# A change to a kernel

A Trainium2 kernel in raw Bass. Each change is traced through the code before it is run; then its result is given, and at the end why.

## The inputs

From the reference program:

~~~python
D_MODEL = 1024
BATCH = 1
SEQ = 256
DEPTH = 1
CHUNK = 64
SSM_INNER = 1024
SSM_HEAD_DIM = 64
SSM_HEADS = SSM_INNER // SSM_HEAD_DIM
SSM_GROUPS = 2
SSM_STATE = 128
SSM_CONV = 4
SSM_CONV_DIM = SSM_INNER + 2 * SSM_GROUPS * SSM_STATE
LRU_WIDTH = 1024
LRU_BLOCKS = 16
LRU_BLOCK = LRU_WIDTH // LRU_BLOCKS
LRU_CONV = 4
LRU_C = 8.0
FFN_DIM = 3072
FFN_CONV = 3
N_BRANCHES = 2
RMS_EPS = 1e-6
IN_SPLITS = (
    SSM_INNER,
    SSM_INNER + SSM_CONV_DIM,
    SSM_INNER + SSM_CONV_DIM + SSM_HEADS,
    SSM_INNER + SSM_CONV_DIM + SSM_HEADS + LRU_WIDTH,
    SSM_INNER + SSM_CONV_DIM + SSM_HEADS + 2 * LRU_WIDTH,
)
N_IN = SSM_INNER + SSM_CONV_DIM + SSM_HEADS + 2 * LRU_WIDTH + N_BRANCHES * D_MODEL
N_BRANCH = 4
BRANCH_W = D_MODEL // 2
DN_HEADS = 4
DN_DK = BRANCH_W // DN_HEADS
DN_DV = BRANCH_W // DN_HEADS
DN_CHUNK = 64
CONV_W = 4
GM_GROUPS = 4
GM_CH = BRANCH_W // GM_GROUPS
GM_CHUNK = 128
SW_HEADS = 8
SW_KV_HEADS = 2
SW_HD = BRANCH_W // SW_HEADS
def setup_inputs(seed=0):
    out = dict(first_inputs(seed))
    for name, value in second_inputs(seed + 1).items():
        if name != "x":
            out[name + "_2"] = value
    return out
def setup_inputs(seed=0):
    import zlib
    import numpy as np
    out = dict(_drawn_inputs(seed))
    spreads = {}
    factors = {'lru_br': 27.634,
     'lru_bi': 8.0,
     'gate_b': 7.344,
     'ffn_conv_b': 2.719,
     'norm_mem_2': 8.0,
     'gm_norm_2': 15.675,
     'sinks_2': 42.408,
     'a_log_2': 4.158,
     'dt_bias_2': 3.186,
     'dn_norm_2': 8.0,
     'spatial_b_2': 8.0}
    for name, (base, spread) in spreads.items():
        noise = np.random.default_rng([zlib.crc32(name.encode()), seed]).standard_normal(out[name].shape)
        drawn = base * np.exp(spread * noise) if base else spread * noise
        out[name] = __import__('jax').numpy.asarray(drawn.astype(out[name].dtype))
    for name, factor in factors.items():
        out[name] = (out[name] * factor).astype(out[name].dtype)
    return out
~~~

## The kernel

This version passes the check below. Parts that the changes do not touch are left out, as marked.

~~~python
from contextlib import ExitStack
import numpy as np
import concourse.bass as bass
from concourse import mybir
F = mybir.dt.float32
R = mybir.dt.float32r
BF = mybir.dt.bfloat16
I32 = mybir.dt.int32
ALU = mybir.AluOpType
ACT = mybir.ActivationFunctionType
AX = mybir.AxisListType
MUL, ADD, SUB, MAX, MIN = ALU.mult, ALU.add, ALU.subtract, ALU.max, ALU.min
P = 128
T = 256
# ... lines 15 to 45 left out
        for half in range(2):
# ... lines 47 to 76 left out
        for kind, half in STEPS[at]:
# ... lines 78 to 83 left out
        for half in range(2):
# ... lines 85 to 132 left out
class Tally:
    def __init__(self, sem):
        self.sem, self.n, self.at = sem, 0, {}
    def now(self, *event):
        self.n += 1
        self.at[event] = self.n
        return self.sem, 1
    def of(self, *event):
        return self.sem, self.at.get(event, 1) if Tally.counting else self.at[event]
    def also(self, *event):
        self.at[event] = self.n
    def last(self):
# ... lines 145 to 155 left out
FIRST, LAST = {}, {}
for _q, (_c, _u) in enumerate(UNITS):
    FIRST.setdefault(STREAM[_c][0], _q)
    LAST[STREAM[_c][0]] = _q
NR, NS = 5, 4
RAW_CHUNKS = {"xbc4": 0, "xbc5": 1, "xbc0": 2}
MIDDLE = [name for name, _, _ in STREAM[[s[0] for s in STREAM].index("dnq0"):[s[0] for s in STREAM].index("gt3_0_0")]]
class Walk:
    def __init__(self, split):
        self.split, self.q, self.split_to, self.t, self.lanes = split, 0, 0, 0, []
    def unit(self, ahead=NS - 1):
# ... lines 167 to 170 left out
    def ahead(self, q):
        while self.split_to <= q:
            if self.split_to != SPARE:
                self.split(self.split_to)
            self.split_to += 1
    def four(self, ticks):
        us = [self.unit(3 - j) for j in range(4)]
# ... lines 178 to 187 left out
    def until(self, t):
        while self.t < t:
            yield
# ... lines 191 to 245 left out
    before, had = {}, {}
    for name, b in bank.items():
        before[name] = had.get(b)
        had[b] = name
    return bank, before
BANK, BEFORE = bank_table()
# ... lines 252 to 274 left out
def build_program(nc, first, gates, ws, par, con, masks, bd, rows, swt, xin, xtok, min_, post, decay, gates2, out):
    ctx = ExitStack()
    with ctx:
# ... lines 278 to 285 left out
        PB = [ctx.enter_context(nc.psum_tensor(f"bank{i}", [P, 512], F)) for i in range(8)]
# ... lines 287 to 320 left out
        HX = sb("hx", [P, 2, 8, T], R)
        Hh, Hl = HX[:, 0, :, :], HX[:, 1, :, :]
        SM = sb("sm", [P, 394])
# ... lines 324 to 334 left out
        ROWR = ar(20, T)
        RAWX = (ar(21, 2, T), ar(23, 2, T), ar(12, 2, T))
# ... lines 337 to 381 left out
        U, S = ar(4, 2, 4, 128), ar(78, 4, 128)
        M2 = (ar(40, 2, 512), ar(48, 2, 512))
        GTH = (ar(27, 2, 512), ar(31, 2, 512))
# ... lines 385 to 395 left out
        dtc = cols_dt[:, 0:2, :]
        dtt = [SM[:, i:i + 32].rearrange("p (a b) -> p a b", a=2) for i in (160, 192, 224)]
# ... lines 398 to 406 left out
        def half(bank, j):
            return PB[bank][:, T * j:T * j + T]
        def two(bank):
            return PB[bank][:, :].rearrange("p (k t) -> p k t", k=2)
# ... lines 411 to 425 left out
        hi, lo, unit = tally("split_hi"), tally("split_lo"), tally("unit")
        a_xw, d_xw = tally("xw_hi"), tally("xw_lo")
        a_sq, d_add, p_norm, d_rs = tally("norm_square"), tally("norm_add"), tally("norm_sum"), tally("norm_rsqrt")
        d_f, a_hh, d_hl, g_hl = tally("normed"), tally("h_hi"), tally("h_lo"), tally("h_lo2")
        a_ev, d_ev = tally("evac_act"), tally("evac_dve")
        a_cv, d_cv, a_silu = tally("conv_first"), tally("conv_taps"), tally("conv_silu")
        d_const, a_const, g_const = tally("const_dve"), tally("const_act"), tally("const_pool")
        p_dt, a_dt, d_dt = tally("dt_pe"), tally("dt_act"), tally("dt_dve")
# ... lines 434 to 448 left out
        p_tok, d_acc, p_m2, a_m2 = tally("tokens_done"), tally("acc"), tally("merged2_turned"), tally("merged2_hi")
# ... lines 450 to 546 left out
        def pe_program(e):
            walk = Walk(lambda q: None)
            def mm(o, l, r, st=True, sp=True):
                return e.matmul(o, l, r, start=st, stop=sp, skip_group_check=True)
            def tr(o, i):
                return e.transpose(o, i, ident[0:i.shape[0], 0:i.shape[0]])
            def weights(q, a):
                return [w.rearrange("p (a b) -> p a b", a=a) for w in (high(q), low(q))]
            def high_ready(q):
                e.wait_ge(*hi.of(q))
            def low_ready(q):
                e.wait_ge(*lo.of(q))
            def bank_free(name):
                if BEFORE[name] is not None:
                    e.wait_ge(*evacuated(BEFORE[name]))
            def chunk(name, xh, xl, beside=()):
                b, n = BANK[name], LAST[name] - FIRST[name] + 1
                for j in range(n):
                    q = walk.unit()
                    wh, wl = weights(q, 8)
# ... lines 567 to 582 left out
                    for k in range(8):
# ... lines 584 to 588 left out
                        mm(half(b, j), wh[:, k, :], xl[:, k, :], False, False)
                    low_ready(q)
                    for k in range(8):
                        m = mm(half(b, j), wl[:, k, :], xh[:, k, :], False, k == 7)
                    m.then_inc(*unit.now(q))
                    walk.tick()
            def chunk_by_units(name, xh, xl, high_of, low_of):
                b = BANK[name]
                for j in range(2):
                    q = walk.unit(NS - 1 - j)
                    wh, wl = weights(q, 8)
                    high_ready(q)
                    if j == 0:
                        bank_free(name)
                    for k in range(8):
# ... lines 604 to 616 stand in the diff
                    q = walk.unit()
                    wh, wl = weights(q, 8)
                    high_ready(q)
                    bank_free((name, j))
                    b = BANK[name, j]
                    for k in range(8):
                        if k == 6:
                            walk.mid()
                        mm(two(b), wh[:, k, :], HX[:, :, k, :], k == 0, False)
                    low_ready(q)
                    for k in range(8):
                        m = mm(half(b, 1), wl[:, k, :], Hh[:, k, :], False, k == 7)
                    m.then_inc(*unit.now(q))
                    walk.tick()
            def chunk_by_k(name, xh, xl, high_of, low_of):
# ... lines 632 to 650 left out
            def turned(name, u, k0, xh, xl, first, last, tokens=(0, 1)):
                wh, wl = weights(u, 2)
                for tt in tokens:
                    if first:
                        bank_free((pair(name), tt))
                    o, sl = PB[BANK[pair(name), tt]][:, :], slice(128 * tt, 128 * tt + 128)
                    for kk in range(2):
                        mm(o, xh[:, k0 + kk, sl], wh[:, kk, :], first and kk == 0, False)
                        mm(o, xl[:, k0 + kk, sl], wh[:, kk, :], False, False)
                    if tt == tokens[0]:
                        low_ready(u)
                    for kk in range(2):
                        m = mm(o, xh[:, k0 + kk, sl], wl[:, kk, :], False, last and kk == 1)
                    if tt == 0 and last and len(tokens) == 2:
                        m.then_inc(*p_tok.now(name))
                    if tt == 0 and len(tokens) == 2:
                        walk.mid()
                return m
            def out_project(names, tag, xh, xl, ready, ticks):
                for n, name in enumerate(names[:2]):
                    for j in range(2):
# ... lines 672 to 674 left out
                        turned(name, u, 2 * j, xh, xl, j == 0, False).then_inc(*unit.now(u))
                    if n == 0:
                        yield
                us = walk.four(ticks)
                for tt in range(2):
                    for i, u in enumerate(us):
# ... lines 681 to 686 left out
                        elif i % 2 == 1:
                            m.then_inc(*p_tok.now(tag, 0, i // 2))
                yield
            def turn_tile(tt):
                e.wait_ge(*a_ns.of("scaled", "pre2", tt, 0))
                e.wait_ge(*d_ns.of("scaled", "pre2", tt, 1))
                if tt == 0:
                    for b in (0, 3):
                        bank_free(("turn", "pre2", b))
                for k in range(8):
                    m = tr(PB[TILE_BANK[tt][k // 4]][:, 128 * (k % 4):128 * (k % 4) + 128], XS[:, tt, 128 * k:128 * k + 128])
                m.then_inc(*p_ht.now("pre2", tt))
            def turn_rows(tag, tt):
                def turn():
                    e.wait_ge(*a_ns.of("scaled", tag, tt, 0))
                    e.wait_ge(*d_ns.of("scaled", tag, tt, 1))
# ... lines 703 to 734 left out
            def norm_spread(tag, bank):
                e.wait_ge(*d_rs.of(tag))
                spread(bank, 0, 0, True).then_inc(*p_norm.now(tag, "row"))
            def ssd_lane():
                yield from walk.until(3)
                e.wait_ge(*a_dt.of("raw"))
# ... lines 741 to 747 stand in the diff
                mm(PB[6][:, 32:48], INCL[:, :], adt[:, 0, :])
                mm(PB[6][:, 48:64], ones, adt[:, 0, :], True, False)
                mm(PB[6][:, 48:64], INCL[:, :], adt[:, 1, :], False, True)
                mm(PB[6][0:16, 64:192], adt[:, 0, :], INCL[:, :])
                mm(PB[6][0:16, 192:320], adt[:, 0, :], ones, True, False)
                mm(PB[6][0:16, 192:320], adt[:, 1, :], INCL[:, :], False, True).then_inc(*p_dt.now("cols"))
                for g in range(2):
# ... lines 755 to 757 left out
                    e.wait_ge(*(d_ssd.of("cb", 0) if g else d_ev.of("xbc0")))
# ... lines 759 to 768 left out
                def y_pair(t):
# ... lines 770 to 775 left out
                    else:
                        e.wait_ge(*d_dt.of("cols"))
# ... lines 778 to 1065 left out
            for i in range(4):
                if i % 2 == 0:
                    q = walk.unit()
                wh, wl = weights(q, 4)
# ... lines 1070 to 1132 left out
            def down_rows(u, j, tt):
                wh, wl = weights(u, 2)
# ... lines 1135 to 1141 left out
                for c in range(2):
                    m = mm(os[c], Fh(j)[:, sl], wl[:, c, :], False, j == 23)
                    if j == 23 and c == 0:
                        m.then_inc(*p_tok.now("fpost", tt, 0))
# ... lines 1146 to 1150 left out
            for j in range(24):
# ... lines 1152 to 1155 left out
                else:
                    chunk(f"fu{j}", Hh, Hl)
                if j % 2 == 1 and 3 <= j < 23:
                    down((j - 3) // 2)
            us = walk.four(3)
            for tt, i in ((0, 0), (0, 1), (1, 0), (0, 2), (0, 3), (1, 1), (1, 2), (1, 3)):
                if tt == 0:
                    high_ready(us[i])
                    e.wait_ge(*(d_fp.of("low") if i == 3 else g_fl.of(20 + i)))
                m = down_rows(us[i], 20 + i, tt)
                if tt == 1:
                    m.then_inc(*unit.now(us[i]))
                elif i == 3:
                    m.then_inc(*p_tok.now("fpost", 0, 1))
            for i in range(2):
                for j in range(2):
# ... lines 1172 to 1206 stand in the diff
                mm(PB[6][0:16, 0:T], BAS[:, k, :], Hh[:, k, :], k == 0, False)
                m = mm(PB[6][0:8, 0:T], BAS[:, k, 0:8], Hl[:, k, :], False, k == 7)
            m.then_inc(*p_rw.now("ba"))
            for i in range(6):
                chunk(f"dnq{i}", Hh, Hl)
            def rows_of_tokens(name):
                for i in range(2):
                    for j in range(2):
                        u = walk.unit()
                        high_ready(u)
                        turned(f"{name}{i}", u, 4 * i + 2 * j, Hh, Hl, i == 0 and j == 0, i == 1 and j == 1).then_inc(*unit.now(u))
                        walk.tick()
            rows_of_tokens("vv")
            for name in ("xmq0", "xmq1", "swq0", "swq1", "swkv", "xmz0", "xmz1"):
                chunk(name, Hh, Hl)
# ... lines 1222 to 1224 left out
            for at, n in enumerate(ORDER):
                yh, yl = BRB[at % 2]
                for kind, hf in STEPS[at]:
# ... lines 1228 to 1236 left out
                    for j in range(2 if kind == "up" else 0):
# ... lines 1238 to 1244 left out
                        turned(f"up{n}_{hf}", u, 2 * j, yh, yl, j == 0, j == 1).then_inc(*unit.now(u))
# ... lines 1246 to 1250 left out
        def act_program(e):
# ... lines 1252 to 1264 left out
            def chunk_done(name):
                e.wait_ge(*unit.of(LAST[name]))
            def conv_first(name, tiles, w, nt, taps, bias):
                for src, o, i in tiles:
                    if bias is None:
                        m = act(o, src, ACT.Copy, scale=pc(w, (taps - 1) * nt + i))
                    else:
                        m = act(o, src, ACT.Identity, scale=pc(w, (taps - 1) * nt + i), bias=pc(bias, i))
# ... lines 1273 to 1278 stand in the diff
                e.wait_ge(*ready)
                e.activation(o, src, ACT.Square, scale=1.0 / 32, accum_out=row_stats(kind, tt)[0][:, c:c + 1]).then_inc(*a_ns.now(tag, tt, c))
            def post_squares(tag, tt, c):
                squares(tag, 0, tt, c, PB[POST_BANK[tag][tt][c]][:, :], XS[:, tt, halves(c)], post_done(tag, tt, c))
            def x_squares(post, pre, tt, c):
                squares(pre, 1, tt, c, XT[:, tt, halves(c)], XS[:, tt, halves(c)], d_ns.of("x", post, tt, c))
            def root(tag, kind, tt):
                s, o, r, t, h, b = row_stats(kind, tt)
                e.wait_ge(*d_ns.of(tag, tt, "b"))
                e.wait_ge(*a_ns.of(tag, tt, 1))
                act(r, s[:, 1:2], ACT.Sqrt, bias=b).then_inc(*a_ns.now(tag, tt, "root"))
            def sqrt_table():
                act(SM[:, 392:393], ones[:, 0:1], ACT.Sqrt)
            def scaled(tag, tt):
                e.wait_ge(*d_ns.of(tag, tt, "rs"))
                act(XS[:, tt, halves(0)], XT[:, tt, halves(0)], ACT.Copy, scale=row_stats(1, tt)[1]).then_inc(*a_ns.now("scaled", tag, tt, 0))
            def tile_parts(tt, ks):
                for k in ks:
                    act(Hh[:, k, 128 * tt:128 * tt + 128], PB[TILE_BANK[tt][k // 4]][:, 128 * (k % 4):128 * (k % 4) + 128], ACT.Copy,
                        scale=pc("pre2", k)).then_inc(*a_hh.now("pre2", tt, k))
            def second_norm(q):
                post, pre = "fpost", "pre2"
                walk.ahead(q)
                post_squares(post, 0, 0)
                post_squares(post, 0, 1)
                root(post, 0, 0)
                walk.ahead(q + 2)
                post_squares(post, 1, 0)
                x_squares(post, pre, 0, 0)
                post_squares(post, 1, 1)
                root(post, 0, 1)
# ... lines 1310 to 1328 stand in the diff
                e.wait_ge(*unit.of(SPARE))
                act(BAS[:, :, 0:8], BAW, ACT.Copy).then_inc(*a_rw.now("w"))
            def token_norm(post, pre, q, between):
                kept, last, ready = 4, "mk1", q + 5
                post_squares(post, 0, 0)
                post_squares(post, 0, 1)
                root(post, 0, 0)
                walk.ahead(q + 1)
# ... lines 1337 to 1339 left out
                root(post, 0, 1)
                x_squares(post, pre, 0, 1)
                root(pre, 1, 0)
                walk.ahead(q + 2)
# ... lines 1344 to 1352 left out
                for k in range(8):
                    if k == kept:
                        chunk_done(last)
                    act(Hh[:, k, :], half(TURN_BANK[pre][k // 2], k % 2), ACT.Copy, scale=pc(pre, k)).then_inc(*a_hh.now(pre, k))
            def conv_lane():
                for i, t in T_SILU.items():
                    yield from walk.until(t)
                    e.wait_ge(*d_cv.of(f"xbc{i}"))
                    x2 = XBC[:, 2 * i:2 * i + 2, :]
                    act(x2, x2, ACT.Silu).then_inc(*a_silu.now(i))
                for j in range(24):
# ... lines 1364 to 1369 left out
                    if j >= 8:
                        e.wait_ge(*unit.of(LAST[f"fd{(j - 8) // 2}"]))
                    elif j == 0:
                        chunk_done("wo1_1")
# ... lines 1374 to 1382 left out
            def mem_evac(name, o, i):
                chunk_done(name)
                act(o[:, 2 * i:2 * i + 2, :], two(BANK[name]), ACT.Copy).then_inc(*a_ev.now(name))
            def ssd_lane():
# ... lines 1387 to 1393 stand in the diff
                for h in range(16):
                    yield from walk.until(T_HEAD + h)
                    e.wait_ge(*d_ssd.of("seg", h))
                    act(DEC[h % 8], DEC[h % 8], ACT.Exp).then_inc(*a_ssd.now("exp", h))
                for t in range(4):
                    yield from walk.until(46 + t)
                    sl = slice(2 * t, 2 * t + 2)
# ... lines 1401 to 1403 left out
            def lru_lane():
                yield from walk.until(19)
                e.wait_ge(*d_lru.of("abs"))
                act(lam[:, 1, :], lam[:, 1, :], ACT.Exp, scale=-1.0).then_inc(*a_lru.now("exp"))
                tr, ti = SC0, SC1
                for k in range(8):
                    yield from walk.until(T_LRU[k])
                    e.wait_ge(*p_lru.of(k))
                    if k == 0:
                        e.wait_ge(*d_hl.of("mix", 6))
# ... lines 1414 to 1425 left out
                act(XC[:, :, :], XC[:, :, :], ACT.Sqrt, scale=0.25).then_inc(*a_lru.now("root"))
# ... lines 1427 to 1437 left out
            def rows_lane():
# ... lines 1439 to 1447 left out
                act(bat[0], bat[0], ACT.Exp, scale=-1.0).then_inc(*a_rw.now("exp"))
# ... lines 1449 to 1453 left out
                e.wait_ge(*p_rw.of("rows"))
                act(r12, PB[6][0:12, 32:288], ACT.Copy).then_inc(*a_rw.now("rows"))
# ... lines 1456 to 1515 left out
            def gm_xm_lane():
# ... lines 1517 to 1531 left out
                for gp in range(2):
                    yield from walk.until(196 + 2 * gp)
                    e.wait_ge(*p_gm.of("t", gp))
                    act(BRB[1][0][:, 2 * gp:2 * gp + 2, :], two(7), ACT.Copy).then_inc(*a_br.now(1, gp))
# ... lines 1536 to 1548 left out
            e.wait_ge(*d_const.of("one"))
            act(SM[:, 392:393], SM[:, 392:393], ACT.Sqrt)
            e.wait_ge(s_first, 16)
            act(DTS[:, :, 0:16], DTX, ACT.Copy).then_inc(*a_dt.now("w"))
# ... lines 1553 to 1567 left out
            act(NW[:, 2, 0:2], NW[:, 1, 0:2], ACT.Sqrt).then_inc(*a_sq.now("mix", "root"))
# ... lines 1569 to 1574 left out
            def gates(i):
                walk.cols(f"g{i}", i == 0)
                chunk_done(f"g{i}")
                if i == 0:
                    e.wait_ge(*d_const.of("hb"))
                if i == 7:
                    e.wait_ge(*g_const.of("masks"))
                for j in range(2):
                    k = 2 * i + j
                    m = act(GG[:, k, :], half(BANK[f"g{i}"], j), ACT.Tanh, bias=hgb[:, k:k + 1], scale=0.5)
                m.then_inc(*a_ev.now(f"g{i}"))
            def xbc_first(i):
                name = f"xbc{i}"
                if name in RAW_CHUNKS:
                    e.wait_ge(*d_ev.of(name))
                    src = [RAWX[RAW_CHUNKS[name]][:, j, :] for j in range(2)]
                else:
# ... lines 1592 to 1602 stand in the diff
                xbc_first(i - 1)
                walk.cols(f"xbc{i}")
            for i in range(4):
                name = f"lx{i}"
# ... lines 1607 to 1609 left out
                chunk_done(name)
                conv_first(name, [(half(BANK[name], j), XC[:, 2 * i + j, :], 2 * i + j) for j in range(2)], "lcw", 8, 4, "lcb")
                walk.cols(f"z{i}")
                chunk_done(f"z{i}")
                act(ZS[:, 2 * i:2 * i + 2, :], two(BANK[f"z{i}"]), ACT.Tanh, scale=0.5).then_inc(*a_ev.now("tanh", f"z{i}"))
            for i in range(4):
                walk.cols(f"ly{i}")
                chunk_done(f"ly{i}")
                act(LY[:, 2 * i:2 * i + 2, :], two(BANK[f"ly{i}"]), ACT.Copy).then_inc(*a_ev.now(f"ly{i}"))
# ... lines 1619 to 1632 left out
            for i in range(4):
                walk.cols(f"ps{i}")
                e.wait_ge(*d_ev.of("sum", f"ps{i}"))
# ... lines 1636 to 1650 left out
            for j in range(24):
                name = f"fu{j}"
                walk.cols(name, j == 0)
                e.wait_ge(*(d_ev.of(name) if name in APART else unit.of(LAST[name])))
# ... lines 1655 to 1780 left out
        def dve_program(e):
# ... lines 1782 to 1790 left out
            def tt(o, a, b, op):
                return e.tensor_tensor(o, a, b, op)
# ... lines 1793 to 1799 left out
            def chunk_done(name):
                e.wait_ge(*unit.of(LAST[name]))
# ... lines 1802 to 1822 left out
            def newton(tag, rows3, n):
# ... lines 1824 to 1829 left out
                ts(v, v, -0.5, MUL).then_inc(*d_rs.now(tag, "half"))
                e.wait_ge(*d_rs.last())
                for r in range(3):
# ... lines 1833 to 1843 left out
                    else:
                        tt(t, o, o, MUL).then_inc(*d_rs.now(tag, "oo", r))
                        e.wait_ge(*d_rs.last())
                        tt(t, t, v, MUL).then_inc(*d_rs.now(tag, "t", r))
                        e.wait_ge(*d_rs.last())
                        stt(o, t, 1.5, o, ADD, MUL).then_inc(*(d_rs.now(tag) if r == 2 else d_rs.now(tag, "o", r)))
                        if r < 2:
                            e.wait_ge(*d_rs.last())
            def h_parts(tag, f, x, w, bank, between):
                e.wait_ge(*p_norm.of(tag, "row"))
                for k in range(9):
# ... lines 1855 to 1858 left out
                    if k % 2:
                        q = k - 1
                        e.wait_ge(*a_hh.of(tag, q))
                        tt(Hl[:, q, :], f[:, q, :], Hh[:, q, :].bitcast(F), SUB).then_inc(*d_hl.now(tag, q))
# ... lines 1863 to 1866 left out
            def row_rsqrt(tag, kind, tt):
                s, o, r, t, h, b = row_stats(kind, tt)
                e.wait_ge(*d_ns.of(tag, tt, "b"))
                e.wait_ge(*a_ns.of(tag, tt, 1))
                ts(h, s[:, 1:2], b, ADD, -0.5, MUL).then_inc(*d_ns.now(tag, tt, "half"))
                e.wait_ge(*a_ns.of(tag, tt, "root"))
                e.reciprocal(o, r).then_inc(*d_ns.now(tag, tt, "guess"))
                e.wait_ge(*d_ns.last())
                ts(t, o, o, MUL, h, MUL).then_inc(*d_ns.now(tag, tt, "t"))
                e.wait_ge(*d_ns.last())
                ts(o, t, 1.5, ADD, o, MUL).then_inc(*d_ns.now(tag, tt, "rs"))
                e.wait_ge(*d_ns.last())
# ... lines 1879 to 1884 left out
            def post_added(tag, tt):
                for c in range(2):
                    x = XT[:, tt, halves(c)]
                    e.wait_ge(*d_ns.of("weighted", tag, tt, c))
                    if (tag, tt, c) == ("post2", 1, 1):
                        for name, sl in ((("first",), slice(512, 768)), ((), slice(768, 1024))):
                            stt(XT[:, 1, sl], OT[:, 1, sl], row_stats(0, 1)[1], XT[:, 1, sl], MUL,
                                ADD).then_inc(*d_ns.now("x", tag, 1, 1, *name))
                        continue
                    stt(x, OT[:, tt, halves(c)], row_stats(0, tt)[1], x, MUL, ADD).then_inc(*d_ns.now("x", tag, tt, c))
            def scaled(tag, tt):
# ... lines 1896 to 1902 stand in the diff
            def second_norm(q):
                post, pre = "fpost", "pre2"
                walk.ahead(q)
                row_bias(post, 0, 0)
                weighted(post, 0, 0)
                weighted(post, 0, 1)
                row_rsqrt(post, 0, 0)
                post_added(post, 0)
                walk.ahead(q + 2)
                row_bias(post, 0, 1)
                weighted(post, 1, 0)
# ... lines 1914 to 1931 stand in the diff
                tt_(BAS[:, :, 8:16], BAW, BAS[:, :, 0:8].bitcast(F), SUB).then_inc(*d_rw.now("w"))
            def token_norm(post, pre, q):
                row_bias(post, 0, 0)
                weighted(post, 0, 0)
                weighted(post, 0, 1)
                row_rsqrt(post, 0, 0)
                post_added(post, 0)
                walk.ahead(q + 1)
# ... lines 1940 to 1943 left out
                row_rsqrt(post, 0, 1)
# ... lines 1945 to 1952 left out
                for k in range(8):
                    e.wait_ge(*a_hh.of(pre, k | 1))
                    stt(Hl[:, k, :], half(TURN_BANK[pre][k // 2], k % 2), pc(pre, k), Hh[:, k, :].bitcast(F), MUL, SUB).then_inc(*d_hl.now(pre, k))
            def softplus(done, t, x, o, tmp, exp):
                a, z, p = tmp
                ts(a, x, -1.0, MUL).then_inc(*done.now("neg"))
                e.wait_ge(*done.last())
                tt(a, a, x, MAX).then_inc(*done.now("abs"))
                yield from walk.until(t + 1)
                e.wait_ge(*exp)
                ts(z, a, 2.0, ADD).then_inc(*done.now("z"))
                e.wait_ge(*done.last())
                e.reciprocal(z, z).then_inc(*done.now("rz"))
                e.wait_ge(*done.last())
                tt(a, a, z, MUL).then_inc(*done.now("s"))
                e.wait_ge(*done.last())
                tt(z, a, a, MUL).then_inc(*done.now("s2"))
                e.wait_ge(*done.last())
                ts(p, z, 1.0 / 15, MUL).then_inc(*done.now("p", 15))
                yield from walk.until(t + 2)
                for c in (13, 11, 9, 7, 5, 3):
                    e.wait_ge(*done.last())
                    stt(p, p, 1.0 / c, z, ADD, MUL).then_inc(*done.now("p", c))
                e.wait_ge(*done.last())
                stt(p, p, 1.0, a, ADD, MUL).then_inc(*done.now("log"))
                ts(z, x, 0.0, MAX).then_inc(*done.now("relu"))
                e.wait_ge(*done.last())
                stt(o, p, 2.0, z, MUL, ADD).then_inc(*done.now("softplus"))
                e.wait_ge(*done.last())
            def ffn_lane():
# ... lines 1983 to 1988 left out
                    tt(FF[:, j % 2, :], FC[:, 2 * (j % 2), :], FC[:, 2 * (j % 2) + 1, :], MUL).then_inc(*d_fp.now(j))
                yield from walk.until(T_FU[23] + 2)
                e.wait_ge(*a_fh.of(23))
# ... lines 1992 to 2009 stand in the diff
                for g in range(2):
                    yield from walk.until(14 + g)
                    e.wait_ge(*p_ssd.of("cb", g))
# ... lines 2013 to 2017 left out
                e.wait_ge(*d_dt.of("cols"))
                for (q, hf), t in T_XDT.items():
                    yield from walk.until(t)
                    e.wait_ge(*p_ssd.of("xt", q, hf))
                    tt(XDT[:, hf, 8 * q:8 * q + 8, :], PB[3][:, :].rearrange("p (h e) -> p h e", h=8),
                       cols_dt[:, hf, 8 * q:8 * q + 8].unsqueeze(2).to_broadcast([P, 8, 64]), MUL).then_inc(*d_ssd.now("xdt", q, hf))
# ... lines 2024 to 2036 left out
                for h in range(16):
# ... lines 2038 to 2043 left out
                    e.wait_ge(*a_ssd.of("exp", h))
# ... lines 2045 to 2051 left out
                for t in range(4):
# ... lines 2053 to 2055 left out
                    e.wait_ge(*d_ev.of(f"z{t}"))
# ... lines 2057 to 2130 left out
            def dn_lane():
# ... lines 2132 to 2168 left out
                for p in range(2):
# ... lines 2170 to 2172 left out
                    kk = PB[v_of(f"kk{p}")][:, :].rearrange("p (h f w e) -> p h f w e", h=2, f=2, w=2)
# ... lines 2174 to 2305 left out
            def sw_lane():
# ... lines 2307 to 2311 left out
                for n, (i_, a_) in enumerate(SW_ORDER):
# ... lines 2313 to 2318 left out
                    e.wait_ge(*d_sw.last())
# ... lines 2320 to 2322 left out
                    e.wait_ge(*d_sw.last())
                    e.reciprocal(sm_, sm_).then_inc(*d_sw.now("recip", h))
                    e.wait_ge(*d_sw.last())
# ... lines 2326 to 2331 left out
                    e.wait_ge(*d_ev.of("swz1"))
# ... lines 2333 to 2335 left out
            e.memset(SM[:, 392:393], 1.0).then_inc(*d_const.now("one"))
            e.memset(SC1[:, 0, :], 0.0).then_inc(*d_const.now("warm"))
            e.wait_ge(*a_dt.of("w"))
            tt(DTS[:, :, 16:32], DTX, DTS[:, :, 0:16].bitcast(F), SUB).then_inc(*d_dt.now("w"))
# ... lines 2340 to 2360 left out
            ts(h, v, -0.5, MUL).then_inc(*d_rs.now("mix", "half"))
            e.wait_ge(*a_sq.of("mix", "root"))
            e.reciprocal(o, r).then_inc(*d_rs.now("mix", "guess"))
            e.wait_ge(*d_rs.last())
            tt(t, o, o, MUL).then_inc(*d_rs.now("mix", "oo"))
            e.wait_ge(*d_rs.last())
            tt(t, t, h, MUL).then_inc(*d_rs.now("mix", "t"))
            e.wait_ge(*d_rs.last())
# ... lines 2369 to 2375 left out
            walk.unit()
            e.tensor_copy(ROWR, PB[7][:, 0:T]).then_inc(*d_const.now("row"))
            e.wait_ge(s_par, 16)
            walk.tick()
# ... lines 2380 to 2401 stand in the diff
                name = f"lx{i}"
                walk.cols(name)
                if i == 0:
                    xbc_taps(3)
                taps(name, [(half(BANK[name], j), XC[:, 2 * i + j, :], 2 * i + j) for j in range(2)], "lcw", 8, 4)
# ... lines 2407 to 2409 left out
                stt(z2, z2, 1.0, two(BANK[f"z{i}"]), ADD, MUL).then_inc(*d_ev.now(f"z{i}"))
# ... lines 2411 to 2416 left out
            for i in range(4):
                walk.cols(f"pl{i}")
                if i == 2:
                    for k in range(0, 8, 2):
                        e.wait_ge(*a_ya.of(k))
                        tt(Hl[:, k, :], XBC[:, k, :], Hh[:, k, :].bitcast(F), SUB).then_inc(*d_ya.now(k))
                chunk_done(f"pl{i}")
                e.wait_ge(*a_ev.of(f"g{4 + i}"))
                stt(MP[:, 2 * i:2 * i + 2, :], GG[:, 8 + 2 * i:10 + 2 * i, :], 1.0, two(BANK[f"pl{i}"]), ADD, MUL).then_inc(*d_ev.now(f"pl{i}"))
            def merge(i):
# ... lines 2427 to 2429 left out
                stt(o, GG[:, 2 * i:2 * i + 2, :], 1.0, two(BANK[name]), ADD, MUL).then_inc(*d_ev.now(name))
                e.wait_ge(*d_ev.of(name))
                tt(o, o, MP[:, 2 * i:2 * i + 2, :], ADD).then_inc(*d_ev.now("sum", name))
# ... lines 2433 to 2443 left out
            e.wait_ge(*p_norm.of("mem", "row"))
# ... lines 2445 to 2455 left out
            for j in range(24):
                name = f"fu{j}"
                walk.cols(name, j == 0)
                if name in APART:
                    for i in range(2):
                        e.wait_ge(*unit.of(FIRST[name] + i))
                        m = e.tensor_reduce(FSUM[:, 2 * (j % 2) + i, :], two(BANK[name, i]).rearrange("p w t -> p t w"), AX.X, ADD)
                    m.then_inc(*d_ev.now(name))
# ... lines 2464 to 2498 left out
            for at, n in enumerate(ORDER):
                for kind, hf in STEPS[at]:
# ... lines 2501 to 2516 left out
                    for tk in range(2):
                        src, o, ga = PB[BANK[name, tk]][:, :], M2[hf][:, tk, :], GTH[hf][:, tk, :]
# ... lines 2519 to 2542 left out
            def tt(o, a, b, op):
                return e.tensor_tensor(o, a, b, op)
# ... lines 2545 to 2683 left out
def lay_out(i):
# ... lines 2685 to 2704 left out
    rows = lambda v: tiles(v[0]) if v[0].ndim == 1 else np.concatenate([tiles(r) for r in v[0]], 1)
# ... lines 2706 to 2749 left out
~~~

## The check

Each version is built for the chip and then run in the instruction-level simulator with its race detector on. The run must end, and the outputs must be finite and agree with the reference within bounds. A version can fail by a data race, a semaphore race, a deadlock, NaN or inf, wrong values, a read of memory that it has not written, or a refusal by the build. The simulator fills memory that was never written with NaN and refuses most reads of bytes that still belong to an earlier tile.

## Change 1, to the kernel above

~~~diff
--- before.py
+++ after.py
@@ -604,13 +604,13 @@
                         if j == 0:
                             high_of(k)
                         mm(half(b, j), wh[:, k, :], xh[:, k, :], k == 0, False)
-                    low_ready(q)
-                    for k in range(8):
-                        mm(half(b, j), wl[:, k, :], xh[:, k, :], False, False)
                     for k in range(8):
                         if j == 0:
                             low_of(k)
-                        m = mm(half(b, j), wh[:, k, :], xl[:, k, :], False, k == 7)
+                        mm(half(b, j), wh[:, k, :], xl[:, k, :], False, False)
+                    low_ready(q)
+                    for k in range(8):
+                        m = mm(half(b, j), wl[:, k, :], xh[:, k, :], False, k == 7)
                     m.then_inc(*unit.now(q))
             def chunk_apart(name):
                 for j in range(2):
@@ -741,7 +741,7 @@
                 for hf in range(2):
                     m = mm(PB[6][:, 16 * hf:16 * hf + 16], dtr[:, 128 * hf:128 * hf + 128], cn("fold", 16)[0:32, :])
                 m.then_inc(*p_dt.now("raw"))
-                yield from walk.until(8)
+                yield from walk.until(10)
                 e.wait_ge(s_masks, 16)
                 e.wait_ge(*d_dt.of("adt"))
                 adt = dtt[2]
@@ -1172,35 +1172,66 @@
                     u = walk.unit()
                     high_ready(u)
                     e.wait_ge(*g_mh.of(2, 2 * i + j))
-                    for tt in range(2):
-                        m = turned(f"mk{2 + i}", u, 4 * i + 2 * j, Hh, Hl, i == 0 and j == 0, i == 1 and j == 1, (tt,))
-                        if i == 1 and j == 1 and tt == 0:
-                            m.then_inc(*p_tok.now("mk3"))
-                            turn_tile(0)
+                    if i == 1 and j == 1:
+                        wh, wl = weights(u, 2)
+                        rows = [(PB[BANK["mv", tt]][:, :], slice(128 * tt, 128 * tt + 128)) for tt in range(2)]
+                        for tt, (o, sl) in enumerate(rows):
+                            for k in (6, 7):
+                                mm(o, Hh[:, k, sl], wh[:, k - 6, :], False, False)
+                                mm(o, Hl[:, k, sl], wh[:, k - 6, :], False, False)
+                            if tt == 0:
+                                turn_tile(0)
+                        low_ready(u)
+                        for tt, (o, sl) in enumerate(rows):
+                            for k in (6, 7):
+                                m = mm(o, Hh[:, k, sl], wl[:, k - 6, :], False, k == 7)
+                            if tt == 0:
+                                m.then_inc(*p_tok.now("mk3"))
+                    else:
+                        for tt in range(2):
+                            m = turned(f"mk{2 + i}", u, 4 * i + 2 * j, Hh, Hl, i == 0 and j == 0, False, (tt,))
                     m.then_inc(*unit.now(u))
                     if i == 1:
                         walk.tick()
             turn_tile(1)
             us = walk.four(0)
-            for tt in range(2):
-                o, sl = PB[BANK["vu", tt]][:, :], slice(128 * tt, 128 * tt + 128)
-                bank_free(("vu", tt))
-                for i, u in enumerate(us):
-                    high_ready(u)
-                    e.wait_ge(*a_hh.of("pre2", tt, 2 * i + 1))
-                    for kk in range(2):
-                        mm(o, Hh[:, 2 * i + kk, sl], weights(u, 2)[0][:, kk, :], i == 0 and kk == 0, False)
-                    low_ready(u)
-                    for kk in range(2):
-                        mm(o, Hh[:, 2 * i + kk, sl], weights(u, 2)[1][:, kk, :], False, False)
-                for i, u in enumerate(us):
-                    e.wait_ge(*d_hl.of("pre2", tt, 2 * i + 1))
-                    for kk in range(2):
-                        m = mm(o, Hl[:, 2 * i + kk, sl], weights(u, 2)[0][:, kk, :], False, i == 3 and kk == 1)
-                    if tt == 1:
-                        m.then_inc(*unit.now(u))
-                if tt == 0:
-                    m.then_inc(*p_tok.now("vu1"))
+            vu = [(PB[BANK["vu", tt]][:, :], slice(128 * tt, 128 * tt + 128)) for tt in range(2)]
+            def vu_high(tt, i):
+                high_ready(us[i])
+                e.wait_ge(*a_hh.of("pre2", tt, 2 * i + 1))
+                for kk in range(2):
+                    mm(vu[tt][0], Hh[:, 2 * i + kk, vu[tt][1]], weights(us[i], 2)[0][:, kk, :], i == 0 and kk == 0, False)
+            def vu_low_weights(tt, i, last=False):
+                low_ready(us[i])
+                for kk in range(2):
+                    m = mm(vu[tt][0], Hh[:, 2 * i + kk, vu[tt][1]], weights(us[i], 2)[1][:, kk, :], False, last and kk == 1)
+                return m
+            def vu_low_rows(tt, i, last=False):
+                e.wait_ge(*d_hl.of("pre2", tt, 2 * i + 1))
+                for kk in range(2):
+                    m = mm(vu[tt][0], Hl[:, 2 * i + kk, vu[tt][1]], weights(us[i], 2)[0][:, kk, :], False, last and kk == 1)
+                return m
+            bank_free(("vu", 0))
+            vu_high(0, 0)
+            vu_low_weights(0, 0)
+            vu_high(0, 1)
+            vu_low_rows(0, 0)
+            vu_low_rows(0, 1)
+            vu_low_weights(0, 1)
+            vu_high(0, 2)
+            vu_low_rows(0, 2)
+            vu_high(0, 3)
+            vu_low_rows(0, 3)
+            vu_low_weights(0, 2)
+            bank_free(("vu", 1))
+            vu_high(1, 0)
+            vu_low_weights(0, 3, True).then_inc(*p_tok.now("vu1"))
+            vu_low_weights(1, 0)
+            for i in range(1, 4):
+                vu_high(1, i)
+                vu_low_weights(1, i)
+            for i in range(4):
+                vu_low_rows(1, i, i == 3).then_inc(*unit.now(us[i]))
             e.wait_ge(*d_rw.of("w"))
             e.wait_ge(*a_ev.of("free", "vu", 0))
             for k in range(8):
@@ -1273,6 +1304,8 @@
                 m.then_inc(*a_cv.now(name))
             def h_parts(tag, f):
                 for k in range(8):
+                    if k == 4:
+                        walk.ahead(FIRST["g0"])
                     e.wait_ge(*d_f.of(tag, k))
                     act(Hh[:, k, :], f[:, k, :], ACT.Copy).then_inc(*a_hh.now(tag, k))
             def squares(tag, kind, tt, c, src, o, ready):
@@ -1310,19 +1343,17 @@
                 x_squares(post, pre, 0, 1)
                 root(pre, 1, 0)
                 walk.ahead(q + 3)
+                scaled(pre, 0)
                 x_squares(post, pre, 1, 0)
                 x_squares(post, pre, 1, 1)
+                root(pre, 1, 1)
                 walk.ahead(q + 4)
-                scaled(pre, 0)
-                root(pre, 1, 1)
-                walk.ahead(q + 5)
                 scaled(pre, 1)
                 e.wait_ge(*p_ht.of(pre, 0))
-                tile_parts(0, range(6))
-                walk.ahead(q + 6)
+                tile_parts(0, range(4))
+                walk.ahead(q + 5)
                 chunk_done("mk3")
-                e.wait_ge(*d_hl.of(pre, 0, 5))
-                tile_parts(0, (6, 7))
+                tile_parts(0, range(4, 8))
                 walk.ahead(q + 7)
                 e.wait_ge(*p_ht.of(pre, 1))
                 tile_parts(1, range(8))
@@ -1387,7 +1418,7 @@
                 yield from walk.until(2)
                 e.wait_ge(*p_dt.of("dt"))
                 act(dtr, PB[6][0:32, 0:T], ACT.Copy).then_inc(*a_dt.now("raw"))
-                yield from walk.until(5)
+                yield from walk.until(7)
                 act(aneg, pc("alog", 0, 16), ACT.Exp).then_inc(*a_dt.now("a"))
                 e.wait_ge(*d_dt.of("abs"))
                 act(dtt[0], dtt[0], ACT.Exp, scale=-1.0).then_inc(*a_dt.now("exp"))
@@ -1592,11 +1623,12 @@
                     chunk_done(name)
                     src = [half(BANK[name], j) for j in range(2)]
                 conv_first(name, [(src[j], XBC[:, 2 * i + j, :], 2 * i + j) for j in range(2)], "cw", 12, 4, "cb")
-            walk.ahead(FIRST["xbc0"] + 4)
+            walk.ahead(FIRST["xbc0"] + 5)
             xbc_first(4)
             walk.cols("xbc0")
-            walk.ahead(LAST["g0"] + 2)
+            walk.ahead(LAST["g0"] + 3)
             xbc_first(5)
+            walk.ahead(LAST["g0"] + 5)
             gates(0)
             for i in range(1, 4):
                 gates(i)
@@ -1896,7 +1928,7 @@
                 ts(XS[:, tt, halves(1)], XT[:, tt, halves(1)], row_stats(1, tt)[1], MUL).then_inc(*d_ns.now("scaled", tag, tt, 1))
             def tile_lows(tt, ks):
                 for k in ks:
-                    e.wait_ge(*a_hh.of("pre2", tt, min(k | 3, 5) if tt == 0 and k < 6 else k | 3))
+                    e.wait_ge(*a_hh.of("pre2", tt, k | 3))
                     cols = slice(128 * tt, 128 * tt + 128)
                     stt(Hl[:, k, cols], PB[TILE_BANK[tt][k // 4]][:, 128 * (k % 4):128 * (k % 4) + 128], pc("pre2", k),
                         Hh[:, k, cols].bitcast(F), MUL, SUB).then_inc(*d_hl.now("pre2", tt, k))
@@ -1914,18 +1946,17 @@
                 row_bias(pre, 1, 0)
                 weighted(post, 1, 1)
                 row_rsqrt(post, 0, 1)
+                row_rsqrt(pre, 1, 0)
+                scaled(pre, 0)
                 post_added(post, 1)
                 walk.ahead(q + 3)
-                row_rsqrt(pre, 1, 0)
-                scaled(pre, 0)
                 row_bias(pre, 1, 1)
-                walk.ahead(q + 4)
                 row_rsqrt(pre, 1, 1)
                 scaled(pre, 1)
+                walk.ahead(q + 4)
+                tile_lows(0, range(4))
                 walk.ahead(q + 5)
-                tile_lows(0, range(6))
-                walk.ahead(q + 6)
-                tile_lows(0, (6, 7))
+                tile_lows(0, range(4, 8))
                 walk.ahead(q + 7)
                 tile_lows(1, range(8))
                 e.wait_ge(*a_rw.of("w"))
@@ -1992,18 +2023,18 @@
                 tt(YBl[:, 7, :], FF[:, 1, :], YBh[:, 7, :].bitcast(F), SUB).then_inc(*d_fp.now("low"))
                 yield
             def ssd_lane():
-                yield from walk.until(4)
+                yield from walk.until(6)
                 e.wait_ge(*p_dt.of("raw"))
                 e.wait_ge(*d_rs.of("mix"))
                 for hf in range(2):
                     m = stt(dtc[:, hf, :], PB[6][:, 16 * hf:16 * hf + 16], NW[:, 0, hf:hf + 1], pc("dtb", 0, 16), MUL, ADD)
                 m.then_inc(*d_dt.now("biased"))
                 e.wait_ge(*d_dt.last())
-                yield from softplus(d_dt, 4, dtc, dtc, dtt, a_dt.of("exp"))
+                yield from softplus(d_dt, 6, dtc, dtc, dtt, a_dt.of("exp"))
                 e.wait_ge(*a_dt.of("a"))
                 adt = dtt[2]
                 stt(adt, dtc, -1.0, aneg.unsqueeze(1).to_broadcast([P, 2, 16]), MUL, MUL).then_inc(*d_dt.now("adt"))
-                yield from walk.until(8)
+                yield from walk.until(10)
                 e.wait_ge(*p_dt.of("cols"))
                 e.tensor_copy(acs, PB[6][0:16, 64:320]).then_inc(*d_dt.now("acs"))
                 ts(cols_dt[:, 2:4, :], PB[6][:, 32:64].rearrange("p (a b) -> p a b", a=2), -1.0, MUL).then_inc(*d_dt.now("cols"))
@@ -2380,22 +2411,30 @@
             ts(hbr, pc("br", 0, 8), 0.5, MUL)
             ts(hbi, pc("bi", 0, 8), 0.5, MUL)
             ts(hgb, pc("gb", 0, 16), 0.5, MUL).then_inc(*d_const.now("hb"))
+            def xbc_normed(i):
+                name = f"xbc{i}"
+                chunk_done(name)
+                e.wait_ge(*d_const.of("row"))
+                tt(RAWX[RAW_CHUNKS[name]], two(BANK[name]), ROWR.unsqueeze(1).to_broadcast([P, 2, T]),
+                   MUL).then_inc(*d_ev.now(name))
             def xbc_taps(i):
                 name = f"xbc{i}"
                 src = [half(BANK[name], j) for j in range(2)]
                 if name in RAW_CHUNKS:
-                    tmp = RAWX[RAW_CHUNKS[name]]
-                    chunk_done(name)
-                    tt(tmp, two(BANK[name]), ROWR.unsqueeze(1).to_broadcast([P, 2, T]), MUL).then_inc(*d_ev.now(name))
-                    src = [tmp[:, j, :] for j in range(2)]
+                    src = [RAWX[RAW_CHUNKS[name]][:, j, :] for j in range(2)]
                 taps(name, [(src[j], XBC[:, 2 * i + j, :], 2 * i + j) for j in range(2)], "cw", 12, 4, i == 0)
+            xbc_normed(4)
             walk.ahead(FIRST["xbc0"] + 4)
             xbc_taps(4)
             walk.cols("xbc0")
             walk.cols("g0", True)
+            xbc_normed(5)
+            walk.ahead(LAST["g0"] + 3)
             xbc_taps(5)
             for i in range(1, 4):
                 walk.cols(f"g{i}")
+                if i == 1:
+                    xbc_normed(0)
                 xbc_taps(i - 1)
                 walk.cols(f"xbc{i}")
             for i in range(4):
~~~

### Trace

1. The diff, hunk by hunk.
 - `chunk_by_units`: the `xl` products move ahead of `low_ready(q)`. Same bank and unit semaphore.
 - PE `ssd_lane`: tick 8 becomes 10, for bank 6.
 - PE `mk3` last unit written out with `turn_tile(0)` inside. `vu` is rewritten as three helpers in a new order (`p_tok`, `unit`, banks `vu` 0 and 1).
 - ACT `h_parts`: `walk.ahead(FIRST["g0"])` at k == 4.
 - ACT `second_norm`: `scaled`, `root` and `ahead` reordered. `tile_parts(0)` is split 4+4, and the wait on `d_hl(pre,0,5)` is removed.
 - ACT `ssd_lane`: 5 becomes 7.
 - ACT xbc section: deeper `ahead` calls.
 - DVE `tile_lows`: wait index is now `k | 3`.
 - DVE `second_norm`: reordered.
 - DVE `ssd_lane`: 4 becomes 6, 8 becomes 10.
 - DVE: `xbc_normed` split out of `xbc_taps`.

2. `chunk_by_units`. For j = 0 the sequence is high·high with start at k == 0, then `low_of(k)` with `xl`, then `low_ready(q)` with `wl`, stop at k == 7. Each of the three products still appears eight times. `unit.now(q)` sits on the last matmul, after the last reads of `wh` and `wl`. For j = 1 the start flag clears the bank's written bits, but half 0 is already complete and is not added to again. This closes.

3. `mk3` last unit, i = j = 1. The k values are 6 and 7, the same as `4 * i + 2 * j`, and `wh[:, k - 6]` gives 0 and 1. No start flag is needed because `mk2` opened the bank. Does a transpose between the high and low products harm the open group? `turn_tile` writes `TILE_BANK[0]`, and the Trainium skill (PSUM) says clearing reaches only the bank written. The table rows are left out, but the transpose already ran beside the open tt = 1 group. `p_tok.now("mk3")` is on the tt = 0 last matmul, and the common `m.then_inc(*unit.now(u))` takes the tt = 1 last matmul.

4. Overwriting `Hh` and `Hl` while `mk3` reads them. ACT waits `p_ht.of(pre, 0)`, then writes k = 0..3 of columns 0..127. Readers of k = 0..3 are the i = 0 units, issued before the transposes, and the Trainium skill (TensorE) states that matmuls complete in program order. For k = 4..7 ACT first runs `chunk_done("mk3")`. DVE `tile_lows` writes `Hl` k = 0..3 after `a_hh` 3, and 4..7 after `a_hh` 7, which follows that same wait. The tt = 1 columns wait for `p_ht` 1, after all of `mk3`. No overlap remains.

5. Does the removed `d_hl(pre,0,5)` wait open a PSUM collision between ACT and DVE? `TILE_BANK[tt][k // 4]` puts k = 0..3 in one bank and 4..7 in another. DVE reads the first only after `a_hh` 3, when ACT is done with it, and the second only after `a_hh` 7. The old wait existed because 4, 5 and 6, 7 were handled apart inside one bank. With 4+4 the need is gone.

6. `vu` products. Token half 0: high 0,1,2,3; low weights 0,1,2,3; low rows 0,1,2,3, each once. Start is in `vu_high(0, 0)`, stop on `vu_low_weights(0, 3, True)` with `p_tok` "vu1". Half 1: high 0, weights 0, the pairs for 1..3, then rows 0..3 incrementing `unit` in order. The last use of `us[i]` is `vu_low_rows(1, i)`, so slot release is late enough. The second group's start is in another bank key with its own `bank_free`.

7. Cycle in `second_norm`? Take ACT: `root(post,0,1)`, `x_squares(0,1)`, `root(pre,1,0)`, `ahead(q+3)`, `scaled(pre,0)`, `x_squares(1,*)`, `root(pre,1,1)`. DVE: `row_rsqrt(post,0,1)`, `row_rsqrt(pre,1,0)`, `scaled(pre,0)`, `post_added(post,1)`, `ahead(q+3)`, `row_bias(pre,1,1)`, `row_rsqrt(pre,1,1)`. ACT's `scaled(pre,0)` needs DVE's "rs", which needs only the ACT root before `ahead(q+3)`. `x_squares(1,*)` needs `post_added`, which DVE reaches without the later ACT work. DVE's low split of q+3 needs the high split, already issued. No cycle.

8. XS in the same stretch: `x_squares` for tt = 1 writes `XS[:, 1]`, while `scaled(pre,0)` fills `XS[:, 0]`. DVE's half follows its wait on `a_ns.of(tag, tt, 1)`. Disjoint.

9. Splits near `vu`, reading `mk2` and `mk3` as q..q+3 and `vu` as q+4..q+7. ACT `ahead(q+5)` needs unit q done, an i = 0 unit. `ahead(q+7)` needs q+3, just waited for. DVE `ahead(q+4)` comes before `tile_lows`, and PE's low waits (q+4, q+5, q+6, q+7) rise in the order DVE produces them. None of the DVE steps waits for a `vu` result.

10. `xbc_normed`. It waits `chunk_done` and "row", writes `RAWX`, and increments `d_ev`, in the order 4, 5, 0. ACT's `xbc_first` waits for that value. The taps read `RAWX` in the same way as before, and every raw chunk is normalised before its taps: 4 before `ahead`, 5 after the `g0` columns, 0 at i == 1.

11. Deeper splits with NS = 4. Read the order as xbc4, xbc5, xbc0, g0, g1, so xbc0 is 4,5 and g0 is 6,7. ACT `ahead(9)` needs unit 5 done. Can PE stop before it on `a_dt.of("raw")` at tick 3? `chunk` increments `unit` before `walk.tick()`, so if xbc0 starts at tick 0 or 1, unit 5 is issued first. The earlier PE ticks are left out. The printed part of the DVE prelude has one tick before these columns. `ahead(10)` needs unit 6, and `ahead(12)` needs unit 8. Unit 8's low half is in DVE's `ahead(FIRST["xbc0"] + 4)`. DVE gives `d_ev` xbc5 before its own `ahead(10)`, and ACT issues high 10 before `xbc_first(5)`. That chain runs forward.

12. `h_parts` with `ahead(6)` needs unit 2, an xbc5 product of un-normalised input, not of `Hh`. Whether DVE has split the low halves by then stands in left-out lines; the printed ones show no cycle.

13. Lanes: PE raw at 3, DVE 6, ACT exp 7, DVE softplus 7 and 8, PE cols 10, DVE cols 10, first `cb` at 14. ACT waits "abs" from DVE tick 6, and DVE tick 7 waits ACT tick 7. The whole chain moved by two together.

14. Weighing. No data order is broken in the printed lines. The riskiest new access is `tile_parts(0, range(4, 8))` over `Hh` that `mk3` reads, closed by `chunk_done("mk3")`. The residual doubt is a slot cycle from the deeper `ahead` calls, where the tick prelude is not printed. A pass is forecast.

Verdict before the run: it passes the check (chance of passing: 74 in 100).

### Result

The version passed the check.

## Why change 1 passed

A near version failed with a data race:

~~~text
RaceCondition: Single-core race (core 0)
READ(t_arena) without proper synchronization with prior op WRITE(t_arena) which is DVE instruction #43, but this READ is only synchronized with DVE instructions through #39.
Prior Instruction I-2397 : DVE TensorCopy out=[dt.float32@t_arena_set+5120:[[23040, 128], [1, 256]]] in=[dt.float32@bank7_set:[[512, 128], [1, 256]]]  update:S[s_const_dve]++1
Current Instruction I-2403 : DVE TensorTensor wait:S[s_unit]>=2 out=[dt.float32@t_arena_set+5376:[[23040, 128], [1, 512]]] in=[dt.float32@bank2_set:[[512, 128], [1, 512]], dt.float32@t_arena_set+5120:[[23040, 128], [0, 2], [1, 256]]] op=AluOpType.mult  update:S[s_evac_dve]++1
~~~

From that version to this one:

~~~diff
--- before.py
+++ after.py
@@ -605,11 +605,11 @@
                             high_of(k)
                         mm(half(b, j), wh[:, k, :], xh[:, k, :], k == 0, False)
-                    low_ready(q)
-                    for k in range(8):
-                        mm(half(b, j), wl[:, k, :], xh[:, k, :], False, False)
                     for k in range(8):
                         if j == 0:
                             low_of(k)
-                        m = mm(half(b, j), wh[:, k, :], xl[:, k, :], False, k == 7)
+                        mm(half(b, j), wh[:, k, :], xl[:, k, :], False, False)
+                    low_ready(q)
+                    for k in range(8):
+                        m = mm(half(b, j), wl[:, k, :], xh[:, k, :], False, k == 7)
                     m.then_inc(*unit.now(q))
             def chunk_apart(name):
@@ -2415,4 +2415,5 @@
                 name = f"xbc{i}"
                 chunk_done(name)
+                e.wait_ge(*d_const.of("row"))
                 tt(RAWX[RAW_CHUNKS[name]], two(BANK[name]), ROWR.unsqueeze(1).to_broadcast([P, 2, T]),
                    MUL).then_inc(*d_ev.now(name))
~~~

The place most easily broken is the first read of `ROWR`. The change moves the multiply for `xbc4` ahead of `walk.ahead(FIRST["xbc0"] + 4)`, by calling `xbc_normed(4)` directly. Its operand comes from `e.tensor_copy(ROWR, PB[7][:, 0:T]).then_inc(*d_const.now("row"))` on the same engine.

`chunk_done(name)` covers only the matmuls. `e.wait_ge(*d_const.of("row"))` orders the multiply after the copy.

The near version lacks that wait, and the message names the pair. I-2397 writes t_arena at 5120, which is 20 × 256, `ROWR`. I-2403 reads 5120 and writes 5376, which is 21 × 256, the `RAWX` slot of `xbc4`. Its only wait is `s_unit` >= 2, and it was synchronized with DVE through #39 while the write is #43.

The deciding rule is the message's: a same-engine read needs a synchronized write. The Trainium skill (VectorE) agrees that program order does not make such a read safe, but reports that one intervening DVE op removed the stale read. The `hbr`, `hbi` and `hgb` ops stand between here, so the checker is stricter than that measurement; a chip was not run.

Before the change the multiply followed `walk.ahead`.

The other near-version hunk only reorders products within the unit.

The trace in hindsight. Step 10 decided it, but thinly: it records that `xbc_normed` waits for "row" without saying that the wait orders a read after a write on one engine. Step 14 then ranks `tile_parts(0, range(4, 8))` as the riskiest access, while the near run broke at `ROWR`.

Step 13 overstates in saying that the whole chain moved by two: the ticks 4, 5 and 8 did, while PE raw at 3 and the first `cb` at 14 stayed. 

Step 11 assumed the order of the stream and the tick prelude, both left out; the `s_unit` >= 2 wait in the message fits `xbc4` as units 0 and 1. Steps 3 and 12 also rested on left-out lines. The pass settles, for the simulator, the doubts about a slot cycle and the removed `d_hl` wait.

To carry over. When an operation is moved earlier on the Vector engine, find the wait that orders each operand's write before it, same-engine writes included, because the checker does not accept program order for them.
